# A change to a kernel

A Trainium2 kernel in raw Bass. Each change is traced through the code before it is run; then its result is given, and at the end why.

## The inputs

From the reference program:

~~~python
D_MODEL = 1024
BATCH = 1
SEQ = 512
DEPTH = 2
N_META = 16
N_EVEN = (DEPTH + 1) // 2
N_ODD = DEPTH // 2
S5_WIDTH = D_MODEL // 2
S5_GROUP = 16
S5_GROUPS = S5_WIDTH // S5_GROUP
S5_STATE = 64
S5_DT_MIN = 0.001
S5_DT_MAX = 0.1
SB_HEAD_DIM = 64
SB_WIDTH = D_MODEL // 2
SB_HEADS = SB_WIDTH // SB_HEAD_DIM
SB_BLOCK = 128
HG_WIDTH = D_MODEL
HG_DK = 128
HG_HEADS = HG_WIDTH // HG_DK
HG_DV = HG_WIDTH // HG_HEADS
HG_CHUNK = 64
D_FF = 4 * D_MODEL
IN_AB = S5_WIDTH + 3 * SB_WIDTH
IN_C = 4 * HG_WIDTH
ALPHA = (2.0 * DEPTH) ** 0.25
BETA = (8.0 * DEPTH) ** -0.25
LN_EPS = 1e-5
RMS_EPS = 1e-6
kernel_name = 'hybrid_s5_stickbreak_hgrn2_deepnorm_meta'
~~~

The reference program's inputs, by name, type and shape:

~~~text
x: float32 [1, 512, 1024]
meta: float32 [16, 1024]
w_in_ab: float32 [1, 1024, 2048]
s5_lam_re: float32 [1, 32, 64]
s5_lam_im: float32 [1, 32, 64]
s5_log_dt: float32 [1, 32]
s5_b_re: float32 [1, 32, 64, 16]
s5_b_im: float32 [1, 32, 64, 16]
s5_c_re: float32 [1, 32, 16, 64]
s5_c_im: float32 [1, 32, 16, 64]
s5_d: float32 [1, 32, 16]
s5_w_glu: float32 [1, 512, 512]
s5_b_glu: float32 [1, 512]
w_out_ab: float32 [1, 1024, 1024]
w_in_c: float32 [1, 1024, 4096]
hgrn_gamma: float32 [2, 1024]
hgrn_norm_g: float32 [1, 1024]
w_out_c: float32 [1, 1024, 1024]
ln_mix_g: float32 [2, 1024]
ln_mix_b: float32 [2, 1024]
mlp_w_up: float32 [2, 1024, 4096]
mlp_b_up: float32 [2, 4096]
mlp_w_down: float32 [2, 4096, 1024]
mlp_b_down: float32 [2, 1024]
ln_mlp_g: float32 [2, 1024]
ln_mlp_b: float32 [2, 1024]
~~~

## The kernel

This version passes the check below. Parts that the changes do not touch are left out, as marked.

~~~python
from contextlib import ExitStack
import concourse.bass as bass
from concourse import mybir
ALU = mybir.AluOpType
ACT = mybir.ActivationFunctionType
F32 = mybir.dt.float32
F32R = mybir.dt.float32r
I32 = mybir.dt.int32
P = 128
D = 1024
KC = D // P
SEQ, NMETA = 512, 16
L = SEQ + NMETA
# ... lines 14 to 19 left out
SLOT = 2048
# ... lines 21 to 29 left out
RING = 3
STAGES = {}
def _plan():
    slot = tile = 0
    layer1 = [(f"{w}{p}", 1, n) for p in range(NPAIR) for w, n in (("f", 2), ("q", 2), ("i", NBLK))]
    for name, slots, tiles in [
        ("uqk", 6, 12), ("v", 2, 2 * NBLK), ("glu", 1, 4), ("out_ab", 4, 8),
        *[(f"{w}0{q}", 4, 8) for q in range(4) for w in ("up", "down")],
        *layer1, ("g", 4, 8), ("out_c", 4, 8),
        *[(f"{w}1{q}", 4, 8) for q in range(4) for w in ("up", "down")],
    ]:
        STAGES[name] = (slot, slots, tile, tiles)
# ... lines 42 to 44 left out
NSLOTS = _plan()
TOK = {"q0", "q1", "q2", "q3", "g", "out_c", *[f"{w}1{q}" for q in range(4) for w in ("up", "down")]}
IN_TMP = ["glu", "up00", "down00", "up10", "down10"]
LN_STAGE = ["out_ab", "down03", "out_c", "down13"]
QUADS = [f"up{layer}{q}" for layer in range(2) for q in range(1, 4)]
# ... lines 50 to 52 left out
              (2, 1), (2, 6), (1, 4), (1, 3), (2, 5), (2, 2), (2, 7),
              (3, 1), (3, 6), (2, 4), (2, 3), (3, 2), (3, 7), (3, 5), (3, 4), (3, 3)]
QUAD_BANKS = ((4, 5, 6), (7, 2, 3))
LOW_LN = {STAGES[name][0] + STAGES[name][1] + 2: n for n, name in enumerate(LN_STAGE[:3])}
HALF_OUT = {0: 0, 2: 4}
PIECES = {(0, 6): (0,), (0, 7): (1,), (1, 2): (2,), (1, 4): (3,)}
AFTER = {0: [("up00", 0), ("up00", 1), ("up00", 2), ("up00", 3)],
         1: [("f0", 0), ("f0", 1), ("q0", 0), ("q0", 1)],
         2: [("up10", 0), ("up10", 1), ("up10", 2), ("up10", 3)]}
AHEAD = {"up00": 2, "f0": 1, "q0": 1, "up10": 2}
def tmp_before(name):
    return sum(STAGES[n][3] for n in IN_TMP[:IN_TMP.index(name)])
def _emptied():
    count, table = {"act": 0, "dve": 0}, []
    for name, (_, _, _, tiles) in STAGES.items():
        for t in range(tiles):
            if name in QUADS:
                table.append((None, 0))
                continue
            by = "dve" if name == "glu" or name[0] in "fq" or name in LN_STAGE or name[:4] == "down" and name[5] in "12" else "act"
            count[by] += 1
            table.append((by, count[by]))
    return table
EMPTIED = _emptied()
FREE = 1
X = 4
T0 = (1, 3)
ZB = (4, 5, 6, 7, 0, 1)
GLU = STAGES["glu"][0]
RANK = {GLU: GLU + 1, GLU + 1: GLU}
G = STAGES["g"][0]
LOWS_DMA = [3, 4, 5]
# ... lines 85 to 91 stand in the diff
    return len(done) * (k // 4) + done.index((k % 4, m)) + 1
def rank(c):
    return RANK.get(c, c)
def o_bank(i):
    return 2 + i % 2
def y_used(q):
    return 2 * (q + 1) + FREE
NROWS = 13
BIG = 1.0e30
UNIT_A = 432
UNIT = (UNIT_A, 400, 512)
NUNIT = 6 * NPAIR
GATES = {5: (0, 0), 7: (0, 1), 9: (1, 0), 11: (1, 1), 13: (2, 0), 15: (2, 1), 17: (3, 0), 19: (3, 1)}
GLU_HIGH = [4, 12, 16, 20]
GLU_LOW = [9, 14, 18, 22]
class Chunks:
    def __init__(self, chunks):
        self.chunks = chunks
    def __getitem__(self, key):
        return self.chunks[key[1]]
class Chain:
    def __init__(self, eng, sem):
        self.eng, self.sem, self.count = eng, sem, 0
    def step(self, ins):
        ins.then_inc(self.sem, 1)
        self.count += 1
    def settle(self):
        self.eng.wait_ge(self.sem, self.count)
def trunk(nc, x, meta, w_in_ab, s5_lam_re, s5_lam_im, s5_log_dt, s5_b_re, s5_b_im, s5_c_re, s5_c_im,
          s5_d, s5_w_glu, s5_b_glu, w_out_ab, w_in_c, hgrn_gamma, hgrn_norm_g, w_out_c,
          ln_mix_g, ln_mix_b, mlp_w_up, mlp_b_up, mlp_w_down, mlp_b_down, ln_mlp_g, ln_mlp_b, out):
    with ExitStack() as ctx:
        def sb(name, shape, dt=F32, where=ctx):
            return where.enter_context(nc.sbuf_tensor(name, shape, dt))
        def sem(name):
            return ctx.enter_context(nc.semaphore(name))
# ... lines 128 to 131 left out
        sb("ms_a", [P, 2 * SLOT], F32, ms)
        bt = sb("bt", [P, 2, 2, CH, 4, 32], F32, ms)
        sb("ms_b", [P, 2 * SLOT], F32, ms)
# ... lines 135 to 137 left out
        wh = sb("wh", [P, RING, SLOT], F32R)
        raw_home = ExitStack()
        raw = sb("raw", [P, RING, SLOT], F32, raw_home)
        raw_home.close()
        wl = sb("wl", [P, RING, SLOT], F32R)
# ... lines 143 to 150 left out
        tmq = sb("tmq", [P, 2, L])
# ... lines 152 to 218 left out
        ga, ge = tmq[:, 0, :], tmq[:, 1, :]
        rt = [tmq[:, par, :].rearrange("p (a c) -> p a c", a=4) for par in range(2)]
# ... lines 221 to 282 left out
            return (L - start(name)) // 2
        def part(name, ap, a):
            z_ = start(name) + a * width(name)
            return ap[:, z_:z_ + width(name)]
        def hcols(name, ap):
            return halves(ap[:, start(name):L])
        def halves(ap):
            return ap.rearrange("p (a c) -> p a c", a=2)
        def cols(name, ap):
            return ap[:, NMETA:L] if name in TOK else halves(ap)
        def flat(name, ap):
            return ap[:, NMETA:L] if name in TOK else ap
        def ahead(name, t, a):
            b = 2 * ((STAGES[name][2] + t) % 2)
            if name == "q0":
                return pb[:, b + 1, LH - NMETA:L - NMETA] if a else pb[:, b + 1, 0:LH - NMETA]
            if t < 2:
                return pb[:, b + 4 * a, 0:width(name)]
            bank = (2 - b, b + 1)[t - 2] if a else b + 1
            return pb[:, bank, 0:width(name)]
        def ahead_in(name, ap, a):
            if name == "q0":
                return ap[:, LH:L] if a else ap[:, NMETA:LH]
            return part(name, ap, a)
        def ln_bank(name, b):
            return pb[:, b:b + 2, 0:width(name)]
        def ln_part(name, b, a):
            return pb[:, b + a, 0:width(name)]
        rows_in = sem("rows_in")
        bc_in = sem("bc_in")
        x_in = sem("x_in")
        x_in_2 = sem("x_in_2")
# ... lines 315 to 321 stand in the diff
        w_lo_dma = [sem(f"w_lo_dma_{r}") for r in range(RING)]
        c_copied = sem("c_copied")
        low_self = sem("low_self")
        w_quarter = sem("w_quarter")
        tile_done = sem("tile_done")
        emptied_by = {"act": sem("emptied_act"), "dve": sem("emptied_dve")}
        tmp_free = sem("tmp_free")
        consts = sem("consts")
        att_consts = sem("att_consts")
        act_self = sem("act_self")
        dve_self = sem("dve_self")
        xt_done = sem("xt_done")
        xt_res = sem("xt_res")
        ready = sem("ready")
        xt_hi = sem("xt_hi")
        mix_hi = sem("mix_hi")
        mix_ready = sem("mix_ready")
        hid_ready = sem("hid_ready")
        summed = sem("summed")
        d_summed = sem("d_summed")
        sq_added = sem("sq_added")
        half_done = sem("half_done")
        half_tile = sem("half_tile")
        half_out = sem("half_out")
        ln_s1 = sem("ln_s1")
        ln_s2 = sem("ln_s2")
        s1_squared = sem("s1_squared")
        var_out = sem("var_out")
        guessed = sem("guessed")
        guess_in = sem("guess_in")
        ln_hi = sem("ln_hi")
        ln_mean = sem("ln_mean")
# ... lines 354 to 457 left out
        def s_raw(k, i):
            if k % 2 == 0:
                return sraw[:, i, :]
            return (tmq[:, 1, 0:512], s3raw[:, :], tmp[:, 1, 0:512])[i]
# ... lines 462 to 472 left out
        def free_bank(name, t):
            if name[:4] == "down" and name[5] != "0" and t < 2:
                if t == 1:
                    return c12_out, 4 * QUADS.index("up" + name[4:]) + 4
# ... lines 477 to 484 left out
        halves_of = [slice(0, 64), slice(64, 128)]
# ... lines 486 to 489 left out
        def squares(m):
            return sqs[:, :] if m == 0 else tmq[:, m % 2, :]
        def gain_shift(n, m):
            layer, which = divmod(n, 2)
            g, b = 32 * which + 8 * layer + m, 32 * which + 16 + 8 * layer + m
            return cols_a[:, g:g + 1], cols_a[:, b:b + 1]
        @block.sync
        def _(sp_):
# ... lines 498 to 501 left out
            def load(c, src, kcs=KC):
                if c >= RING:
                    free(c - RING)
                sp_.dma_start(raw[:, c % RING, :].rearrange("p (k n) -> p k n", k=kcs), src).then_inc(w_in[c % RING], 16)
# ... lines 506 to 523 left out
            stream("uqk", w_in_ab[0], skip=3)
            stream("v", w_in_ab[0], col0=1536)
            ab = w_out_ab[0].rearrange("(k p) n -> p k n", p=P)
            load(GLU + 1, ab[:, :, 0:256])
            load(GLU + 2, ab[:, :, 256:512])
            sp_.wait_ge(y_done, 4)
            load(GLU, s5_w_glu[0].rearrange("(k p) n -> p k n", p=P), 4)
            stream("out_ab", w_out_ab[0], skip=2)
            def mlp(layer):
                for q in range(4):
                    stream(f"up{layer}{q}", mlp_w_up[layer], col0=1024 * q)
                    stream(f"down{layer}{q}", mlp_w_down[layer][1024 * q:1024 * (q + 1), :])
            mlp(0)
            for p in range(NPAIR):
                stream(f"f{p}", w_in_c[0], col0=D + 256 * p)
                stream(f"q{p}", w_in_c[0], col0=256 * p)
                stream(f"i{p}", w_in_c[0], col0=2 * D + 256 * p)
            stream("g", w_in_c[0], col0=3 * D)
            stream("out_c", w_out_c[0])
            mlp(1)
            ov = out[0].rearrange("(t p) d -> p t d", p=P)
            sp_.wait_ge(ot_copied_act, 4)
            sp_.dma_start(ov[:, 0:2, :], o_tok[:, 0:2, :]).then_inc(out_sem, 16)
            sp_.wait_ge(ot_copied_act, 5)
            sp_.wait_ge(ot_copied, 1)
            sp_.dma_start(ov[:, 2:4, 0:512], o_tok[:, 2:4, 0:512]).then_inc(out_sem, 16)
            sp_.wait_ge(ot_copied_act, 6)
            sp_.dma_start(ov[:, 2, 512:D], o_tok[:, 2, 512:D]).then_inc(out_sem, 16)
            sp_.wait_ge(ot_copied, 2)
            sp_.dma_start(ov[:, 3, 512:D], o_tok[:, 3, 512:D]).then_inc(out_sem, 16)
            sp_.wait_ge(out_sem, 16 * 4)
        @block.gpsimd
# ... lines 556 to 573 stand in the diff
                               w_in_ab[0].rearrange("(k p) n -> p k n", p=P)[:, :, 256 * c:256 * (c + 1)], accum_op=ALU.add).then_inc(w_lo_dma[c % RING], 16)
            def lows(name):
                s0, slots, _, _ = STAGES[name]
                for j in range(AHEAD.get(name, 0), slots):
                    low(s0 + j + 2)
            def low_piece(c, k):
                pool.wait_ge(w_hi, c + 1)
                q = slice(k * SLOT // 4, (k + 1) * SLOT // 4)
                ins = pool.tensor_tensor(wl[:, c % RING, q], raw[:, c % RING, q], wh[:, c % RING, q].bitcast(F32), ALU.subtract)
                ins.then_inc(w_quarter, 1)
                if k == 3:
                    pool.wait_ge(w_quarter, 4 * (LOW_LN[c] + 1))
                    pool.sem_inc(w_lo, 4)
            def lows_ln(n):
                name = LN_STAGE[n]
                s0, slots, _, tiles = STAGES[name]
                per = tiles // slots
                def add(m):
                    pool.wait_ge(squared, 9 * n + m + 1)
                    pool.wait_ge(sq_added, 6 * n + m - 1)
                    pool.tensor_tensor(flat(name, sqs[:, :]), flat(name, sqs[:, :]), flat(name, squares(m)),
                                       ALU.add).then_inc(sq_added, 1)
                for t in range(KC - 1):
                    if t == 4:
                        for m in range(1, 4):
                            add(m)
                    if t >= 4:
                        add(t)
                    if (t + 1) % per == 0:
                        low(s0 + t // per + 2)
                low(s0 + slots + 1)
                if n < 3:
                    for a in range(2):
                        for m in range(KC):
                            pool.wait_ge(ln_out, 16 * n + 8 * a + m + 1)
                            pool.wait_ge(ln_hi, 16 * n + 8 * a + m + 1)
                            pool.tensor_tensor(part(name, hl[:, m, :], a), part(name, h[:, m, :], a),
                                               part(name, hh[:, m, :].bitcast(F32), a), ALU.subtract).then_inc(ready, 1)
# ... lines 612 to 660 left out
            def gelu_out(i):
# ... lines 662 to 667 left out
                pool.tensor_tensor(in_chunks(hl[:, i, :]), by_token(y), in_chunks(hh[:, i, :].bitcast(F32)),
                                   ALU.subtract).then_inc(y_ready, 1)
# ... lines 670 to 683 left out
            def out_low(i):
                pool.wait_ge(mix_hi, 4 + i + 1)
                pool.tensor_tensor(ml[:, i, 16:L], (bc, lf)[i % 2][:, 16:L], mh[:, i, 16:L].bitcast(F32),
                                   ALU.subtract).then_inc(mix_ready, 1)
# ... lines 688 to 694 left out
        def _(pe):
            def arrived(c):
                if c in LOWS_DMA:
                    pe.wait_ge(w_lo_dma[c % RING], 16 * (LOWS_DMA.index(c) // RING + 1))
                elif c in LOWS_DVE:
                    pe.wait_ge(w_lo_dve, LOWS_DVE.index(c) + 1)
                else:
                    pe.wait_ge(w_lo, 4 * LOWS_POOL.index(c) + 4)
            def products(name, t, c, w0, rh, rl, first, last, hi=True, lo=True):
                lh, ll = wh[:, c % RING, w0:w0 + P], wl[:, c % RING, w0:w0 + P]
# ... lines 705 to 717 left out
            def products_half(name, t, c, w0, rh, rl, a, first, last, hi=True, lo=True):
                lh, ll = wh[:, c % RING, w0:w0 + P], wl[:, c % RING, w0:w0 + P]
# ... lines 720 to 726 left out
            def run(name, rh, rl, ready_=None, order=None, cols_=256, kcs=KC, first=0, between=None, norm=None, free=None, quarters=False, tile=0):
                s0, slots, t0, tiles = STAGES[name]
                per = tiles // slots
                for j in range(first, slots):
                    if not (quarters and j == 0):
                        arrived(s0 + j)
                    for k in range(per):
# ... lines 734 to 738 left out
                        elif t0 + t >= 2:
# ... lines 740 to 773 left out
            def last_square(name, n, a):
                pe.wait_ge(squared, 9 * n + 8 + a)
                ones_half(name, 4, a, mean_w, tmq[:, 1, :], False, True).then_inc(ln_s2, 1)
# ... lines 777 to 793 left out
            def run_after(n):
                tiles = AFTER[n]
                s0 = STAGES[tiles[0][0]][0]
                def part_products(k, a, kc, lo):
                    name, t = tiles[k]
                    c, w0 = s0 + k // 2, kc * 256 + (k % 2) * P
                    lh, ll = wh[:, c % RING, w0:w0 + P], wl[:, c % RING, w0:w0 + P]
# ... lines 801 to 843 left out
            def run_tok(name, starts, pieces=None, middle=None):
                s0, slots, t0, _ = STAGES[name]
                per = len(starts)
                for j in range(slots):
                    c = s0 + j
                    arrived(c)
                    for k, (a, rows) in enumerate(starts):
# ... lines 851 to 854 left out
                        elif c in V16 and k == 2:
# ... lines 856 to 859 left out
                        for kc in range(KC):
                            w = slice(kc * 256, (kc + 1) * 256)
                            pe.matmul(o, hh[:, kc, a:a + rows], wh[:, c % RING, w], start=kc == 0, stop=False)
                            pe.matmul(o, hh[:, kc, a:a + rows], wl[:, c % RING, w], start=False, stop=False)
                            mm = pe.matmul(o, hl[:, kc, a:a + rows], wh[:, c % RING, w], start=False, stop=kc == KC - 1)
# ... lines 865 to 869 left out
            def run_quads(name):
                s0, _, t0, _ = STAGES[name]
                k0 = 4 * QUADS.index(name)
                w = width(name)
                before = f"down{name[2]}{int(name[3]) - 1}"
                def ring(c, kc, col):
                    z_ = slice(kc * 256 + col, kc * 256 + col + P)
                    return wh[:, c % RING, z_], wl[:, c % RING, z_]
                def summed_w(k, i, kc):
                    z_ = slice(kc * P, (kc + 1) * P)
# ... lines 880 to 929 left out
            def mlp(layer, n):
                for q in range(4):
                    if q == 0:
                        run_after(n)
                    else:
                        run_quads(f"up{layer}{q}")
                    seen = 8 * (4 * layer + q)
                    run(f"down{layer}{q}", hidh[layer], hidl[layer], lambda k: (hid_ready, seen + k + 1),
                        order=[1, 0, 3, 2, 5, 4, 7, 6] if q else None, norm=2 * layer + 1 if q == 3 else None)
# ... lines 939 to 966 left out
            rows_of = [slice(32 * p, 32 * p + 32) for p in range(4)]
# ... lines 968 to 1038 left out
            def head(g):
                i, n = divmod(g, 6)
                s, hd = divmod(n, 2)
                return i, n, s, hd, slice(64 * hd, 64 * hd + 64)
# ... lines 1043 to 1066 left out
            def z_pair(j):
# ... lines 1068 to 1070 left out
                elif j == 2:
# ... lines 1072 to 1074 left out
                parts = [[(0, 16, L - P, 512), (16, 160, 384, 384), (160, 432, 256, 256)],
                         [(0, 200, 128, 128), (200, 400, 128, 328)],
                         [(0, 256, 0, NMETA), (256, 512, 0, NMETA + 256)]][s]
                for first, (c0, c1, k0, q0) in enumerate(parts):
# ... lines 1079 to 1085 left out
            def acc(g):
# ... lines 1087 to 1096 left out
                elif s == 1:
# ... lines 1098 to 1105 left out
            def pv_pair(j):
# ... lines 1107 to 1110 left out
                parts = [[(496, 4, 0, 16), (368, 3, 16, 160), (240, 2, 160, 432)], [(112, 1, 0, 400)], [(0, 0, 0, 512)]][s]
                for n, (c0, b, w0_, w1) in enumerate(parts):
# ... lines 1113 to 1187 left out
            def chunk_sums(i):
                vc = slice(i * P, (i + 1) * P)
# ... lines 1190 to 1199 left out
            def head_output(i):
                vc = slice(i * P, (i + 1) * P)
# ... lines 1202 to 1214 left out
            def lead_values(p):
                c = V16[p - 1]
                pe.wait_ge(w_in[c % RING], 16 * (c // RING + 1))
                for kc in range(KC):
                    j = 32 * (kc % 4)
                    mm = pe.matmul(pb[j:j + 32, v16_bank(p), 0:256], h[:, kc, 0:32], raw[:, c % RING, kc * 256:(kc + 1) * 256],
# ... lines 1221 to 1263 left out
                pair(p)
            keys(6)
            run("g", hh, hl, between=in_g)
            s0 = STAGES["out_c"][0]
            arrived(s0)
            pe.wait_ge(*free_bank("out_c", 0))
            for kc in range(KC):
                pe.wait_ge(mix_ready, 4 + kc + 1)
                for k in range(2):
                    mm = products("out_c", k, s0, kc * 256 + k * P, mh[:, kc, :], ml[:, kc, :], kc == 0, kc == KC - 1)
                    if kc == KC - 1:
                        mm.then_inc(tile_done, 1)
            run("out_c", mh, ml, first=1, norm=2)
            mlp(1, 2)
            def turn(kc, t):
                return pe.transpose(pb[:, out_bank(t, kc // 4), (kc % 4) * P:(kc % 4 + 1) * P],
                                    h[:, kc, NMETA + t * P:NMETA + (t + 1) * P], ident[:, :])
            for a in range(2):
                for kc in range(KC):
                    pe.wait_ge(ln_out, 48 + 8 * a + kc + 1)
                    if a and kc == 4:
                        pe.wait_ge(ot_copied_act, 2)
                    for t in (2 * a, 2 * a + 1):
                        mm = turn(kc, t)
                        if kc % 4 == 3:
                            mm.then_inc(ot_done, 1)
                    if a == 0 and kc == 0:
                        last_sum("down13", 3, 1)
                    if a == 0 and kc == 1:
                        last_square("down13", 3, 1)
        @block.scalar
        def _(act):
            me = Chain(act, act_self)
# ... lines 1297 to 1308 stand in the diff
                    act.wait_ge(w_hi, c + 1)
                    act.activation(wl[:, c % RING, :], raw[:, c % RING, :], ACT.Copy, scale=-1.0).then_inc(w_neg, 1)
            def quad_high(k, part_):
                c = QUAD_SLOTS[k]
                wide = raw[:, c % RING, :].rearrange("p (k n) -> p k n", k=KC)
                high_ = wh[:, c % RING, :].rearrange("p (k n) -> p k n", k=KC)
                if part_ == "a1":
                    act.wait_ge(w_in[c % RING], 16 * (c // RING + 1))
                    act.activation(high_[:, :, 0:P], wide[:, :, 0:P], ACT.Copy).then_inc(w_hi_a, 1)
                if part_ == "a2":
                    act.wait_ge(s1_summed, k + 1)
                    act.activation(high_[:, :, P:256], wide[:, :, P:256], ACT.Copy).then_inc(w_hi, 1)
                if part_[0] == "s":
                    i = int(part_[1]) - 2
                    act.wait_ge(s_summed[i], k + 1)
                    act.activation(s_high(k, i), s_raw(k, i), ACT.Copy).then_inc(s_hi[i], 1)
            def run(name, empty, ahead_=None):
                s0, slots, t0, tiles = STAGES[name]
                per = tiles // slots
                for t in range(tiles):
                    if name[:2] == "up" and t in (5, 6):
                        for i in (2 * t - 10, 2 * t - 9):
                            act.wait_ge(t_summed, 4 * int(name[2]) + i + 1)
                            act.activation(tth[:, 4 * i:4 * i + 4, 0:width(name)], traw[:, 4 * i:4 * i + 4, 0:width(name)],
                                           ACT.Copy).then_inc(t_hi, 1)
                    act.wait_ge(tile_done, t0 + t + 1)
                    if ahead_ and t < 4:
                        ahead_(t, 1).then_inc(emptied_by["act"], 1)
                        if t == 3:
                            high(s0 + 3)
                        continue
                    empty(t, dense(name, t), (t0 + t) % 2).then_inc(emptied_by["act"], 1)
                    if t % per == 0 and s0 + t // per + 2 < GLU - 1 or s0 > GLU and (t + 1) % per == 0:
# ... lines 1342 to 1357 left out
            for kc in range(KC):
                act.wait_ge(xt_res, 2 * (kc + 1))
                act.activation(hh[:, kc, :], h[:, kc, :], ACT.Copy).then_inc(xt_hi, 1)
# ... lines 1361 to 1373 left out
            def to_uqk(t, o, par):
                if t < 4:
                    return act.activation(uqk[:, t, :].rearrange("p (j a c) -> p a c j", j=CH, a=2),
                                          o.rearrange("p a (c j) -> p a c j", j=CH), ACT.Copy)
                return act.activation(halves(uqk[:, t, :]), o, ACT.Copy, scale=64.0 ** -0.5 if t // 4 == 1 else 1.0)
            def to_tok(dst, rows=lambda k: P):
                def empty(t, o, par):
                    j, k = divmod(t, NBLK)
                    n = rows(k)
                    return act.activation(dst[0:n, k, j * 256:(j + 1) * 256], pb[0:n, 2 * par, 0:256], ACT.Copy)
# ... lines 1384 to 1389 left out
            def apart(o, x_):
                for g in range(2):
                    ins = act.activation(o[:, :, :, 16 * g:16 * g + 16], x_, ACT.Copy, scale=group[:, g:g + 1])
# ... lines 1393 to 1400 left out
            def b_turned(q):
# ... lines 1402 to 1404 left out
                for ri in range(2):
                    ins = act.activation(btt[:, ri].rearrange("p a b -> p (a b)"), pb[:, T0[ri], :], ACT.Copy)
# ... lines 1407 to 1412 left out
            def decays(q):
                if q >= 2:
                    act.wait_ge(ss_ready, q - 1)
                act.activation(rt[q % 2][:, :, 1:NCH], pt[:, 18, 4 * q:4 * q + 4].unsqueeze(2).broadcast_to([P, 4, NCH - 1]),
                               ACT.Copy).then_inc(decays_ready, 1)
            def take_kt(q):
# ... lines 1419 to 1421 left out
                act.activation(kt[:, q % 2].rearrange("p a b -> p (a b)"), pb[:, 1 if q < 3 else 0, 0:P],
                               ACT.Copy).then_inc(kt_copied, 1)
# ... lines 1424 to 1452 left out
            act.activation(ident_r[:, :], ident[:, :], ACT.Copy).then_inc(mask_r, 1)
            act.activation(hide_r[:, :], hide[:, :], ACT.Copy).then_inc(mask_r, 1)
            act.activation(hide0_r[:, :], hide0[:, :], ACT.Copy).then_inc(mask_r, 1)
# ... lines 1456 to 1482 left out
            def outputs(i):
                act.wait_ge(pv_done, 6 * i + 6)
                act.activation(hh[:, i + 4, 16:L], pb[:, o_bank(i), :], ACT.Copy).then_inc(o_hi, 1)
# ... lines 1486 to 1496 left out
            def glu_high(k):
                q = slice(k * SLOT // 4, (k + 1) * SLOT // 4)
                if k == 0:
                    act.wait_ge(w_in[GLU % RING], 16 * (GLU // RING + 1))
                act.activation(wh[:, GLU % RING, q], raw[:, GLU % RING, q], ACT.Copy).then_inc(glu_hi if k < 3 else w_hi, 1)
# ... lines 1502 to 1504 left out
            for g in range(NUNIT):
# ... lines 1506 to 1515 left out
                if g == 7:
                    act.wait_ge(pv0_done, 1)
                    act.activation(hh[:, 4:8, 0:NMETA], pb[:, 3, 256:256 + 4 * NMETA].rearrange("p (a b) -> p a b", a=4),
                                   ACT.Copy).then_inc(o_hi, 1)
# ... lines 1520 to 1523 left out
                if g in GLU_HIGH:
                    glu_high(GLU_HIGH.index(g))
# ... lines 1526 to 1538 left out
            def gated(m):
                act.wait_ge(glu_out, m + 1)
                act.activation(in_chunks(gh[:, m, :]), by_token(uqk[:, m, :]), ACT.Copy).then_inc(mix_hi, 1)
# ... lines 1542 to 1557 left out
            def ahead_out(layer, t, a):
                name = f"up{layer}0"
                return act.activation(part(name, rel[:, t, :], a), ahead(name, t, a), ACT.Relu,
                                      bias=cols_a[:, 64 + 32 * layer + t:65 + 32 * layer + t])
            def run_ln(n):
# ... lines 1563 to 1574 left out
                def last_square(a):
                    act.wait_ge(centred, 13 * n + 12 + a)
                    act.wait_ge(sq_added, 6 * n + 5)
                    act.activation(part(name, tmq[:, 1, :], a), part(name, h[:, 7, :], a), ACT.Square).then_inc(squared, 1)
# ... lines 1579 to 1581 left out
                def guess(a):
                    guess_inv_sqrt(part(name, total[:, :], a), part(name, tmq[:, 0, :], a), var_out, 2 * n + 1 + a)
                for t in range(KC - 1):
                    if t == 4:
                        act.wait_ge(summed, n + 1)
                        act.activation(flat(name, tmq_r[:, 0, :]), flat(name, total[:, :]), ACT.Copy).then_inc(guess_in, 1)
# ... lines 1588 to 1632 left out
            def copy_out(t, g):
                act.wait_ge(ot_done, {(0, 0): 1, (1, 0): 2, (0, 1): 3, (1, 1): 4, (2, 0): 5, (2, 1): 7}[t, g])
                act.activation(o_tok[:, t, 512 * g:512 * (g + 1)], pb[:, out_bank(t, g), :], ACT.Copy).then_inc(ot_copied_act, 1)
            run_ln(0)
            def down(layer, q):
                name = f"down{layer}{q}"
                s0, _, t0, tiles = STAGES[name]
                k = 4 * QUADS.index(f"up{layer}{q + 1}")
                empty = into_tmp(name, ACT.Identity, lambda t: cols_b[:, 32 + 8 * layer + t:32 + 8 * layer + t + 1]) if q == 0 else None
# ... lines 1642 to 1657 left out
            def run_quads(name):
                s0 = STAGES[name][0]
                k0 = 4 * QUADS.index(name)
                c0 = 64 + 32 * int(name[2]) + 8 * int(name[3])
                w = width(name)
                def m1_copy(j):
# ... lines 1664 to 1667 left out
                    act.activation(m1_home(k, w), pb[:, QUAD_BANKS[j % 2][0], 0:w], ACT.Copy).then_inc(m1_out, 1)
# ... lines 1669 to 1712 left out
            def mlp(layer):
                c0 = 64 + 32 * layer
                run(f"up{layer}0", into_tmp(f"up{layer}0", ACT.Relu, lambda t: cols_a[:, c0 + t:c0 + t + 1]),
                    lambda t, a: ahead_out(layer, t, a))
                for q in range(3):
                    down(layer, q)
                    run_quads(f"up{layer}{q + 1}")
                run_ln(2 * layer + 1)
# ... lines 1721 to 1732 left out
            def f_decay(n):
                act.wait_ge(f_b, n + 1)
                act.activation(qd[:, n, :], bc[:, :], ACT.Exp).then_inc(f_exp, 1)
                act.activation(tmq[:, n % 2, :], bc[:, :], ACT.Exp, scale=-1.0).then_inc(f_exp, 1)
            def take_k(i):
                act.wait_ge(k_turned, i + 1)
                act.activation(kdt[0:LEAD, 0, :], pb[0:LEAD, 6, 0:P], ACT.Copy).then_inc(kdt_ready, 1)
                act.activation(kdt[:, 1:4, :], pb[:, 4, 0:3 * P].rearrange("p (a b) -> p a b", a=3), ACT.Copy).then_inc(kdt_ready, 1)
                act.activation(kdt[0:64, 4, :], pb[0:64, 4, 3 * P:4 * P], ACT.Copy).then_inc(kdt_ready, 1)
            def take_o(i):
# ... lines 1743 to 1745 left out
                act.activation(total[:, 16:L], pb[:, 5, :], ACT.Copy).then_inc(o_out, 1)
            def guess(i):
                guess_inv_sqrt(sg[:, 16:L], rg[:, 16:L], ms_out, i + 1)
            def take_v(p, k):
                if p and k == 0:
                    act.wait_ge(v16_done, p)
                    act.activation(v1[:, 0, p * 256:(p + 1) * 256], pb[:, v16_bank(p), 0:256], ACT.Copy).then_inc(emptied_by["act"], 1)
# ... lines 1753 to 1755 left out
                act.activation(v1[0:n, k, p * 256:(p + 1) * 256], dense(f"q{p}", k + 2)[0:n, 0:256],
                               ACT.Copy).then_inc(emptied_by["act"], 1)
            f_gate(0)
            take_v(0, 0)
            f_decay(0)
            take_v(0, 1)
            f_gate(1)
            high(STAGES["f0"][0] + 3)
            take_v(0, 2)
            f_decay(1)
            take_v(0, 3)
            take_v(0, 4)
            high(STAGES["f0"][0] + 4)
            for p in range(1, NPAIR):
                a, b = 2 * p - 2, 2 * p - 1
                s0 = STAGES[f"f{p}"][0]
                take_k(a)
                take_v(p, 0)
                f_gate(2 * p)
                f_decay(2 * p)
                high(s0 + 2)
                f_gate(2 * p + 1)
                take_o(a)
                f_decay(2 * p + 1)
                guess(a)
                high(s0 + 3)
                take_k(b)
                take_v(p, 1)
                take_o(b)
                take_v(p, 2)
                take_v(p, 3)
                guess(b)
                take_v(p, 4)
                high(s0 + 4)
            def take_g(n):
                act.wait_ge(tile_done, STAGES["g"][2] + n + 1)
# ... lines 1792 to 1803 stand in the diff
                act.wait_ge(ho, i + 1)
                act.activation(mh[:, i, 16:L], (bc, lf)[i % 2][:, 16:L], ACT.Copy).then_inc(mix_hi, 1)
# ... lines 1806 to 1811 stand in the diff
                    take_k(7)
                g_sigmoid(n)
                if n % 2 and n != 5:
                    high(G + n // 2 + 2)
                if n == 1:
                    take_o(6)
                    guess(6)
                if n == 4:
                    take_o(7)
                    guess(7)
                    high(G + 4)
            out_high(7)
            run_ln(2)
            mlp(1)
        @block.vector
        def _(dve):
            me = Chain(dve, dve_self)
            lo = Chain(dve, low_self)
            TT, TS, STT = dve.tensor_tensor, dve.tensor_scalar, dve.scalar_tensor_tensor
            def wait_tile(name, t):
                dve.wait_ge(*emptied(name, t))
            dve.memset(lin_b[:, :], 0.0).then_inc(rows_set, 1)
            dve.sem_inc(tmp_free, 2)
            dve.sem_inc(s5_y, FREE)
            def first_low(k):
                dve.wait_ge(w_hi, 1)
                q = slice(k * SLOT // 4, (k + 1) * SLOT // 4)
                TT(wl[:, 0, q], raw[:, 0, q], wh[:, 0, q].bitcast(F32), ALU.subtract).then_inc(w_first, 1)
            for kc in range(KC + 1):
                if kc < KC:
                    b = 4 + 2 * (kc % 2)
                    dve.wait_ge(xt_done, kc + 1)
# ... lines 1844 to 1847 left out
                if kc >= 1:
                    dve.wait_ge(xt_res, 2 * kc)
                    dve.wait_ge(xt_hi, kc)
                    TT(hl[:, kc - 1, :], h[:, kc - 1, :], hh[:, kc - 1, :].bitcast(F32), ALU.subtract).then_inc(ready, 1)
# ... lines 1852 to 1862 left out
            def low_piece(c, k, of):
                q = slice(k * SLOT // of, (k + 1) * SLOT // of)
                if c == GLU and k < 3:
                    dve.wait_ge(glu_hi, k + 1)
                elif k == 0 or c == GLU:
                    dve.wait_ge(w_hi, rank(c) + 1)
                ins = TT(wl[:, c % RING, q], raw[:, c % RING, q], wh[:, c % RING, q].bitcast(F32), ALU.subtract)
# ... lines 1870 to 1885 left out
            step(TT(lbp[:, 1, :], g0, lbp[:, 0, :], ALU.subtract))
            step(TT(lbp[:, 2, :], g1, lbp[:, 0, :], ALU.subtract))
# ... lines 1888 to 1891 left out
            step(TS(T(4), T(4), MAGIC, None, ALU.subtract))
# ... lines 1893 to 1904 left out
            step(TT(lbp[:, 5, :], lbp[:, 5, :], lbp[:, 1, :], ALU.subtract))
# ... lines 1906 to 1923 left out
            step(TT(T(15), T(15), T(14), ALU.subtract))
# ... lines 1925 to 1930 left out
            for k, a, b in [(2, 1, 1), (3, 2, 1), (4, 2, 2)]:
                step(TT(T(16), PR(a), PR(b), ALU.mult))
                step(TT(T(17), PI(a), PI(b), ALU.mult))
                step(TT(PR(k), T(16), T(17), ALU.subtract))
# ... lines 1935 to 1955 left out
            me.step(TT(bb[:, 0], u1, u2, ALU.subtract))
            step(TT(bb[:, 1], u3, u4, ALU.add))
            def powers_times(o, k1, srcr, srci, neg, done, between=None):
# ... lines 1959 to 1963 left out
                step(TT(o[:, 0], o[:, 0], t, ALU.subtract))
# ... lines 1965 to 1968 left out
                if neg:
                    line1 = o[:, 1].rearrange("p a b c -> p (a b c)")
                    STT(line1, line1, -1.0, t.rearrange("p a b c -> p (a b c)"), ALU.mult, ALU.subtract).then_inc(done, 1)
# ... lines 1972 to 1990 left out
            while n < NCH:
# ... lines 1992 to 1996 left out
                step(TT(er[:, :, n:n + m], a_, b_, ALU.subtract))
# ... lines 1998 to 2003 left out
                if n < NCH:
# ... lines 2005 to 2007 left out
                    me.step(TT(ew[:, 0, :], ew[:, 2, :], ew[:, 3, :], ALU.subtract))
# ... lines 2009 to 2023 left out
            for q in range(4):
# ... lines 2025 to 2033 left out
                step(TT(vc, vc, vd, ALU.subtract))
# ... lines 2035 to 2041 left out
                step(TT(sr, va, vc, ALU.subtract))
# ... lines 2043 to 2067 left out
            def outputs_low(i):
                dve.wait_ge(o_hi, i + 2)
                TT(hl[:, i + 4, 16:L], pb[:, o_bank(i), :], hh[:, i + 4, 16:L].bitcast(F32),
                   ALU.subtract).then_inc(o_evac, 1)
# ... lines 2072 to 2075 left out
            for g in range(NUNIT):
# ... lines 2077 to 2087 left out
                if g == 7:
                    dve.wait_ge(o_hi, 1)
                    TT(hl[:, 4:8, 0:NMETA], pb[:, 3, 256:256 + 4 * NMETA].rearrange("p (a b) -> p a b", a=4),
                       hh[:, 4:8, 0:NMETA].bitcast(F32), ALU.subtract).then_inc(o_evac, 1)
# ... lines 2092 to 2095 left out
                if g in GLU_LOW:
                    low_piece(GLU, GLU_LOW.index(g), 4)
            outputs_low(NPAIR - 1)
            t0 = STAGES["glu"][2]
            for m in range(6):
# ... lines 2101 to 2110 left out
                if m >= 2:
                    n = m - 2
                    dve.wait_ge(mix_hi, n + 1)
                    TT(in_chunks(gl[:, n, :]), by_token(uqk[:, n, :]), in_chunks(gh[:, n, :].bitcast(F32)),
                       ALU.subtract).then_inc(mix_ready, 1)
            def quad_sums(k, which):
                c = QUAD_SLOTS[k]
                wide = raw[:, c % RING, :].rearrange("p (k n) -> p k n", k=KC)
                a11, a12, a21, a22 = wide[:, 0:4, 0:P], wide[:, 4:8, 0:P], wide[:, 0:4, P:256], wide[:, 4:8, P:256]
                s2, s3, s4 = (s_raw(k, i).rearrange("p (k n) -> p k n", k=4) for i in range(3))
                if which == "s123":
                    dve.wait_ge(w_in[c % RING], 16 * (c // RING + 1))
# ... lines 2123 to 2135 left out
            def quad_low(k, part_):
                c = QUAD_SLOTS[k]
                wide = raw[:, c % RING, :].rearrange("p (k n) -> p k n", k=KC)
                high_ = wh[:, c % RING, :].rearrange("p (k n) -> p k n", k=KC)
                low_ = wl[:, c % RING, :].rearrange("p (k n) -> p k n", k=KC)
                if part_ == "a1":
                    dve.wait_ge(w_hi_a, k + 1)
                    dve.wait_ge(s_summed[2], k + 1)
                    TT(low_[:, :, 0:P], wide[:, :, 0:P], high_[:, :, 0:P].bitcast(F32), ALU.subtract).then_inc(a1_lo, 1)
                if part_ == "a2":
                    dve.wait_ge(w_hi, rank(c) + 1)
                    dve.wait_ge(s_summed[0], k + 1)
                    TT(low_[:, :, P:256], wide[:, :, P:256], high_[:, :, P:256].bitcast(F32), ALU.subtract).then_inc(a2_lo, 1)
                if part_[0] == "s":
                    i = int(part_[1]) - 2
                    dve.wait_ge(s_hi[i], k + 1)
                    TT(s_low(k, i), s_raw(k, i), s_high(k, i).bitcast(F32), ALU.subtract).then_inc(s_lo[i], 1)
            def x_sums(name):
# ... lines 2154 to 2158 left out
                TT(r1, b11, b12, ALU.subtract).then_inc(t_summed, 1)
                dve.wait_ge(t_summed, 4 * int(name[2]) + 1)
                STT(r2, r1, -1.0, b22, ALU.mult, ALU.subtract).then_inc(t_summed, 1)
                TT(t3, b22, b12, ALU.subtract).then_inc(t_summed, 1)
                dve.wait_ge(t_summed, 4 * int(name[2]) + 2)
                STT(t4, r2, -1.0, b21, ALU.mult, ALU.subtract).then_inc(t_summed, 1)
            def x_low(name, i):
                w = width(name)
                dve.wait_ge(t_hi, 4 * int(name[2]) + i + 1)
                TT(ttl[:, 4 * i:4 * i + 4, 0:w], traw[:, 4 * i:4 * i + 4, 0:w], tth[:, 4 * i:4 * i + 4, 0:w].bitcast(F32),
                   ALU.subtract).then_inc(t_lo, 1)
            def residual(layer, q):
                name = f"down{layer}{q}"
                _, _, t0, tiles = STAGES[name]
                k = 4 * QUADS.index(f"up{layer}{q + 1}")
                for t in range(tiles):
# ... lines 2175 to 2182 left out
                    if q == 0 and t < 4:
                        x_low(f"up{layer}0", t)
# ... lines 2185 to 2198 left out
            def run_quads(name):
                s0 = STAGES[name][0]
                k0 = 4 * QUADS.index(name)
# ... lines 2202 to 2229 left out
                def hid_low(j, row):
# ... lines 2231 to 2233 left out
                    TT(low_, flat(name, y_rows(k, row)), high_.bitcast(F32), ALU.subtract).then_inc(hid_ready, 1)
# ... lines 2235 to 2268 left out
            def layer_norm(n, scale):
# ... lines 2270 to 2287 left out
                for m in range(4):
                    TT(hm(m), hm(m), ln_bank(name, 4), ALU.subtract).then_inc(centred, 1)
                for m in range(4, KC):
                    STT(hm(m), hm(m), scale, ln_bank(name, 4), ALU.mult, ALU.subtract).then_inc(centred, 1)
# ... lines 2292 to 2312 left out
                def variance(a):
                    dve.wait_ge(s1_squared, 2 * n + 1 + a)
                    dve.wait_ge(ln_s2, 2 * n + 1 + a)
                    STT(part(name, total[:, :], a), ln_part(name, 4, a), LN_EPS, part(name, total[:, :], a), ALU.add,
                        ALU.subtract).then_inc(var_out, 1)
                def settle_mean(m, a):
                    hp = part(name, h[:, m, :], a)
                    me.step(TT(hp, hp, ln_part(name, 6, a), ALU.subtract))
                def root(a):
                    inv_sqrt(part(name, tmq[:, 0, :], a), part(name, total[:, :], a), part(name, tmq[:, 1, :], a),
# ... lines 2323 to 2353 left out
            def hidden(name):
                t0 = STAGES[name][2]
                freed = 2 + tmp_before(name)
                for t in range(8):
# ... lines 2358 to 2362 left out
                    a = flat(name, tmq[:, par, :])
# ... lines 2364 to 2370 left out
                    TT(low_, a, high_.bitcast(F32), ALU.subtract).then_inc(hid_ready, 1)
            def mlp(layer):
                hidden(f"up{layer}0")
                low(STAGES[f"up{layer}0"][0] + 5)
                for q in range(3):
                    residual(layer, q)
                    run_quads(f"up{layer}{q + 1}")
                layer_norm(2 * layer + 1, 1.0)
# ... lines 2379 to 2405 left out
            def f_keys(n):
                dve.wait_ge(f_exp, n * 2 + 2)
                me.settle()
                TT(kd[:, n, :], tmp[:, n % 2, :], tmq[:, n % 2, :], ALU.mult).then_inc(f_kd, 1)
# ... lines 2410 to 2436 left out
            def take_ms(i):
                dve.wait_ge(ms_done, i + 1)
                TS(sg[:, 16:L], pb[:, 4, :], RMS_EPS, None, ALU.add).then_inc(ms_out, 1)
# ... lines 2440 to 2444 left out
            def g_clamp(n):
                dve.wait_ge(*emptied("g", n))
                TS(tmq[:, n % 2, 16:L], tmp[:, n % 2, 16:L], -GATE_MAX, None, ALU.max).then_inc(g_clamped, 1)
            def gate(n):
                e = tmq[:, n % 2, 16:L]
                dve.wait_ge(g_gate, n + 1)
                TT(e, e, tmp[:, n % 2, 16:L], ALU.mult).then_inc(g_prod, 1)
                dve.wait_ge(g_prod, n + 1)
                dve.wait_ge(normed, n + 1)
                if n >= 2:
                    dve.wait_ge(mix_ready, 4 + n - 1)
                STT((bc, lf)[n % 2][:, 16:L], on[:, n, 16:L], cols_b[:, 72 + n:73 + n], e, ALU.mult, ALU.mult).then_inc(ho, 1)
            clamp(0)
            clamp(1)
            for n in range(2):
                f_scan(n)
                f_keys(n)
                q_decayed(n)
            dve.wait_ge(consts, 6)
            for p in range(1, NPAIR):
                a, b = 2 * p - 2, 2 * p - 1
                mask_scores(a)
                clamp(2 * p)
                states(a)
                f_scan(2 * p)
                f_keys(2 * p)
                clamp(2 * p + 1)
                f_scan(2 * p + 1)
                take_ms(a)
                f_keys(2 * p + 1)
                q_decayed(2 * p)
                finish(a)
                mask_scores(b)
                q_decayed(2 * p + 1)
                states(b)
# ... lines 2480 to 2493 stand in the diff
                    finish(6)
                    low(G + 2)
                if n == 3:
                    low(G + 3)
                if n == 4:
                    take_ms(7)
                    finish(7)
                    low(G + 4)
                if n == 7:
                    low(G + 5)
            layer_norm(2, ALPHA)
            mlp(1)
            for g in range(2):
                dve.wait_ge(ot_done, 6 + 2 * g)
                dve.tensor_copy(o_tok[:, 3, 512 * g:512 * (g + 1)], pb[:, out_bank(3, g), :]).then_inc(ot_copied, 1)
_INS = ['x', 'meta', 'w_in_ab', 's5_lam_re', 's5_lam_im', 's5_log_dt', 's5_b_re', 's5_b_im', 's5_c_re', 's5_c_im',
        's5_d', 's5_w_glu', 's5_b_glu', 'w_out_ab', 'w_in_c', 'hgrn_gamma', 'hgrn_norm_g', 'w_out_c',
        'ln_mix_g', 'ln_mix_b', 'mlp_w_up', 'mlp_b_up', 'mlp_w_down', 'mlp_b_down', 'ln_mlp_g', 'ln_mlp_b']
def kernel(**inputs):
    import numpy as _np
    import concourse.bacc as _bacc
    from concourse import mybir as _mybir
    from concourse.bass_utils import run_bass_kernel_spmd as _run
    nc = _bacc.Bacc("TRN2", target_bir_lowering=False, num_devices=1)
    arrays, args = {}, []
    for name in _INS:
        a = _np.ascontiguousarray(inputs[name])
        arrays[f"in_{name}"] = a
        args.append(nc.dram_tensor(f"in_{name}", a.shape, _mybir.dt.from_np(a.dtype), kind="ExternalInput").ap())
    args.append(nc.dram_tensor("out_h", (1, SEQ, D), F32, kind="ExternalOutput").ap())
    trunk(nc, *args)
    r = _run(nc, [arrays], core_ids=[0])
    return r.results[0]["out_h"]
~~~

## The check

Each version is built for the chip and then run in the instruction-level simulator with its race detector on. The run must end, and the outputs must be finite and agree with the reference within bounds. A version can fail by a data race, a semaphore race, a deadlock, NaN or inf, wrong values, a read of memory that it has not written, or a refusal by the build. The simulator fills memory that was never written with NaN and refuses most reads of bytes that still belong to an earlier tile. The race detector takes semaphore waits and drains, with what follows from them, as order. Queue order serves between TensorE's matmuls and transposes, except in the row-tile case below; on another engine it does not order a compute instruction's write after an earlier compute instruction's read, whatever the distance. It also counts as data races, when nothing orders them, two engines on one PSUM bank and 32-partition quadrant, reads included; two matmuls from different row tiles of one tiling mode into one bank and quadrant; and two Pool instructions in which different Q7 cores both read or both write the same 16 partitions, the cores being counted from each operand's start partition. A wait on an engine's compute instruction covers its earlier compute instructions. Most reads of SBUF or PSUM bytes last written under another tensor's name are refused, padding included.

## Change 1, to the kernel above

~~~diff
--- before.py
+++ after.py
@@ -85,7 +85,7 @@
 LOWS_DVE = [1, 2, 6, 7, GLU + 1, GLU, *[STAGES[f"down0{q}"][0] + j for q in range(4) for j in range(2)],
             *range(G + 2, G + 6), *[STAGES[f"down1{q}"][0] + j for q in range(4) for j in range(2)]]
 LOWS_POOL = [c for c in range(NSLOTS) if c and c not in LOWS_DVE and c not in LOWS_DMA and c not in QUAD_SLOTS]
-EARLY_HIGH = [STAGES[f"up{layer}0"][0] + 3 for layer in range(2)]
+QUARTER_LOWS = range(STAGES["q1"][0], G + 2)
 V16 = [STAGES[f"i{p}"][0] for p in range(1, NPAIR)]
 def products_before(k, m):
     done = [o for o in QUAD_ORDER if o[1] != 3]
@@ -315,7 +315,6 @@
         w_in = [sem(f"w_in_{r}") for r in range(RING)]
         w_hi = sem("w_hi")
         w_lo = sem("w_lo")
-        hi_quarter = sem("hi_quarter")
         w_lo_dve = sem("w_lo_dve")
         w_first = sem("w_first")
         w_neg = sem("w_neg")
@@ -556,18 +555,14 @@
         def _(pool):
             def low(c):
                 if c in LOWS_POOL:
-                    if c not in EARLY_HIGH:
-                        pool.wait_ge(w_hi, rank(c) + 1)
+                    pool.wait_ge(w_hi, rank(c) + 1)
                     if c in V16:
                         pool.wait_ge(v16_done, V16.index(c) + 1)
-                    for k in range(4):
-                        q = slice(k * SLOT // 4, (k + 1) * SLOT // 4)
-                        if c in EARLY_HIGH and k < 3:
-                            pool.wait_ge(hi_quarter, 3 * EARLY_HIGH.index(c) + k + 1)
-                        elif c in EARLY_HIGH:
-                            pool.wait_ge(w_hi, rank(c) + 1)
+                    parts = 4 if c in QUARTER_LOWS else 1
+                    for k in range(parts):
+                        q = slice(k * SLOT // parts, (k + 1) * SLOT // parts)
                         pool.tensor_tensor(wl[:, c % RING, q], raw[:, c % RING, q], wh[:, c % RING, q].bitcast(F32),
-                                           ALU.subtract).then_inc(w_lo, 1)
+                                           ALU.subtract).then_inc(w_lo, 4 // parts)
             def low_dma(c):
                 pool.wait_ge(w_neg, LOWS_DMA.index(c) + 1)
                 pool.dma_start(wl[:, c % RING, :].rearrange("p (k n) -> p k n", k=KC),
@@ -1297,12 +1292,7 @@
             exp_ln = "natural_log_exp_and_others"
             act.preload_act_table_set(exp_ln)
             def high(c):
-                if c in EARLY_HIGH:
-                    act.wait_ge(w_in[c % RING], 16 * (c // RING + 1))
-                    for k in range(4):
-                        q = slice(k * SLOT // 4, (k + 1) * SLOT // 4)
-                        act.activation(wh[:, c % RING, q], raw[:, c % RING, q], ACT.Copy).then_inc(hi_quarter if k < 3 else w_hi, 1)
-                elif c < NSLOTS:
+                if c < NSLOTS:
                     act.wait_ge(w_in[c % RING], 16 * (c // RING + 1))
                     act.activation(wh[:, c % RING, :], raw[:, c % RING, :], ACT.Copy).then_inc(w_hi, 1)
                 if c in LOWS_DMA:
@@ -1792,12 +1782,14 @@
                 if n >= 2:
                     act.wait_ge(g_prod, n - 1)
                 act.activation(tmp[:, n % 2, 16:L], dense("g", n), ACT.Copy).then_inc(emptied_by["act"], 1)
-            def g_sigmoid(n):
+            def g_softplus(n):
                 e = tmq[:, n % 2, 16:L]
                 act.wait_ge(g_clamped, n + 1)
                 me.step(act.activation(e, e, ACT.Exp, scale=-1.0))
                 me.settle()
                 me.step(act.activation(e, e, ACT.Ln, bias=1.0))
+            def g_sigmoid(n):
+                e = tmq[:, n % 2, 16:L]
                 me.settle()
                 act.activation(e, e, ACT.Exp, scale=-1.0).then_inc(g_gate, 1)
             def out_high(i):
@@ -1806,6 +1798,7 @@
             take_k(6)
             for n in range(8):
                 take_g(n)
+                g_softplus(n)
                 if n >= 1:
                     out_high(n - 1)
                 if n == 2:
@@ -2480,14 +2473,16 @@
                 take_ms(b)
                 finish(b)
             mask_scores(6)
+            g_clamp(0)
             for n in range(8):
-                g_clamp(n)
                 if n == 0:
                     states(6)
                 if n == 2:
                     mask_scores(7)
                 if n == 3:
                     states(7)
+                if n < 7:
+                    g_clamp(n + 1)
                 gate(n)
                 if n == 1:
                     take_ms(6)
~~~

### Trace

1. The hunks in order:
 - Constants: `EARLY_HIGH` goes. `QUARTER_LOWS = range(STAGES["q1"][0], G + 2)` arrives.
 - Semaphores: `hi_quarter` goes.
 - Pool `low(c)`: one or four subtractions over `wl`/`raw`/`wh` slot `c % RING`, `w_lo` raised by `4 // parts`, always behind `w_hi`.
 - Scalar `high(c)`: one full copy raw to wh for each slot, one `w_hi`.
 - Scalar g gate: `g_sigmoid` splits into `g_softplus` (Exp, Ln on `tmq[:, n % 2, 16:L]`) and `g_sigmoid` (last Exp). `g_softplus(n)` goes before `out_high(n - 1)`.
 - Vector g loop: `g_clamp(0)` before the loop, and `g_clamp(n + 1)` before `gate(n)`. Semaphores involved: `emptied_act`, `g_clamped`, `g_gate`, `g_prod`, `ho`.

2. Low parts. For c outside `QUARTER_LOWS`, `parts = 1`, so q = slice(0, 2048) and one instruction adds 4. Inside the range, four instructions of 512 columns add 1 each. `arrived` waits `w_lo` for `4 * LOWS_POOL.index(c) + 4`. Each slot still contributes 4, as does `pool.sem_inc(w_lo, 4)` in `low_piece`. A wait for an intermediate value would be met only later than before, after the whole slot, so it stays safe. The total per slot closes.

3. Is an increment of 4 on a compute instruction allowed? The Trainium skill's overview says that compute semaphores go by 1. The printed lines elsewhere add 4 and 2 only through `sem_inc`. Nothing printed shows the builder refusing `then_inc(w_lo, 4)` on a Pool instruction, and nothing printed shows it accepting one. This remains a small build risk.

4. Early highs. The slots `up00 + 3` and `up10 + 3` formerly raised `hi_quarter` three times and `w_hi` once. Now they raise `w_hi` once through the common branch, so the `w_hi` count for later slots is unchanged. Pool's `low` waits `rank(c) + 1` before any read of `wh`. The removed waits on `hi_quarter` are the only printed ones, and their removal goes with the removed increments. This closes.

5. Scalar chain in the g gate. `g_softplus(n)` waits `g_clamped` for n + 1, runs Exp with `me.step`, settles, and runs Ln with `me.step`. `g_sigmoid(n)` begins with `me.settle()`, so the Ln result is complete before the last Exp reads `e`. The `out_high(n - 1)` between them writes `mh` from `bc` or `lf`, and `e` is not touched. This closes.

6. Does `g_clamp(n + 1)`, moved ahead of `gate(n)`, overwrite `tmq[:, (n + 1) % 2]` while `gate(n - 1)` still reads it? Vector queue order does not cover a write after an earlier read. `g_clamp(n + 1)` waits `*emptied("g", n + 1)`, which `take_g(n + 1)` raises. On Scalar that follows `out_high(n - 1)`, which waits `ho` for n. That increment comes from the final `STT` of `gate(n - 1)`. For n = 1, `g_clamp(2)` writes parity 0 after `take_g(2)`, which follows `out_high(0)` and `ho` >= 1, the last read by `gate(0)`. No race here.

7. That order now depends on `take_g(n + 1)` being reachable before `gate(n)`. Trip n = 0: Vector has run `g_clamp(0)`, runs `states(6)`, then `g_clamp(1)`, which waits for `take_g(1)`. Scalar runs `take_k(6)`, `take_g(0)`, `g_softplus(0)` (`g_clamped` >= 1, supplied) and `g_sigmoid(0)`, then `take_g(1)`, which has no `g_prod` wait at n = 1. Vector passes `g_clamp(1)` and goes on to `gate(0)`. On the printed lines this trip has no cycle.

8. Trip n = 1. Scalar runs `take_g(1)`, `g_softplus(1)` (`g_clamped` >= 2, supplied by `g_clamp(1)`), `out_high(0)` (`ho` >= 1, supplied by `gate(0)`) and `g_sigmoid(1)`. Then `high(G + 2)`, and `if n == 1: take_o(6)`, `guess(6)`. Only after those does Scalar reach `take_g(2)`.

9. What does `guess(6)` need? It calls `guess_inv_sqrt(sg[:, 16:L], rg[:, 16:L], ms_out, i + 1)` with `ms_out` and 7. The body is left out, but a semaphore and a count are its last arguments, and `sg` is what `take_ms` writes under `.then_inc(ms_out, 1)`. The pair loop calls `take_ms(a)` and `take_ms(b)` for p = 1, 2, 3, so `ms_out` stands at 6. The seventh increment is `take_ms(6)`, on Vector under `if n == 1`, after `gate(1)`.

10. Vector at n = 1 now runs `g_clamp(2)` first, then `gate(1)`, then `take_ms(6)`. `g_clamp(2)` waits `*emptied("g", 2)`. In `_emptied` the name "g" is neither "glu" nor starts with f or q, is not in `LN_STAGE` and is not a down stage, so tile 2 of g belongs to "act". Its count is the increment of `take_g(2)`: `act.activation(tmp[:, n % 2, 16:L], dense("g", n), ACT.Copy).then_inc(emptied_by["act"], 1)`. Could another increment supply the count? The table counts each act tile once in stage order, so the counts of g tiles 0 and 1 are used up before it, and the `out_c` stage comes later.

11. The cycle is then: Vector `g_clamp(2)` waits for Scalar `take_g(2)`. Scalar `take_g(2)` stands behind `guess(6)`, which waits for `ms_out` 7. `ms_out` 7 comes from Vector `take_ms(6)`, behind `g_clamp(2)`. Neither queue can pass its wait. In the version before, `g_clamp(2)` stood at the head of trip 2, after `take_ms(6)`, so Scalar got its seventh `ms_out` without it.

12. Could the cycle open if `take_ms(6)` had been done by another line? The printed Vector code calls it only there, and `finish(6)` follows it. The same shape repeats at n = 4: Scalar `guess(7)` comes before `take_g(5)`, Vector `g_clamp(5)` comes before `take_ms(7)`.

13. Remaining trips. At n = 2, `take_k(7)` waits `k_turned` from PE, and Vector does `mask_scores(7)` before `g_clamp(3)`, so nothing is reversed there. At n = 7 the guard `n < 7` avoids a ninth clamp, so eight clamps meet eight `g_clamped` waits. These places close.

14. Weighing: the increment of 4 is only a possible refusal. The reuse of `tmq` and the lows are ordered. The wait cycle between `g_clamp(2)`, `take_g(2)`, `guess(6)` and `take_ms(6)` does not depend on timing and occurs on every schedule, subject only to `guess_inv_sqrt` waiting on the semaphore it is given. The forecast is that Scalar and Vector stop in the g stage at n = 1, and the run never ends.

Verdict before the run: it deadlocks (chance of passing: 3 in 100).

### Result

The version deadlocked.

~~~text
DeadlockException: Deadlock detected!
simulate(): machine quiescent with 16 timeline(s) still parked — deadlock:
  Core 0: DVE waits for ACT, ACT waits for DVE.
  Core 0: DVE is stuck at I-14654 (TensorScalarPtr, kernel.py:2440): emptied_act (Sem119) i
~~~

## Trying a fix

Steps 8 to 11 found this. The stuck Vector TensorScalarPtr at kernel.py:2440 is `g_clamp`, waiting on `emptied_act` (Sem119); the message is cut before the count and names no Scalar line. Step 12's repeat at n = 4 needs the same repair: `take_ms` before the next clamp.

~~~diff
--- before.py
+++ after.py
@@ -2482,5 +2482,5 @@
                 if n == 3:
                     states(7)
-                if n < 7:
+                if n < 7 and n not in (1, 4):
                     g_clamp(n + 1)
                 gate(n)
@@ -2495,4 +2495,6 @@
                     finish(7)
                     low(G + 4)
+                if n in (1, 4):
+                    g_clamp(n + 1)
                 if n == 7:
                     low(G + 5)
~~~

`take_ms(6)` and `take_ms(7)` again precede clamps 2 and 5, so both guesses can finish before `take_g(2)` and `take_g(5)`. The other trips keep the early clamp, and eight clamps remain. Each early clamp still follows `ho` through `take_g`, and its g slot's low part is issued in time. The left-out `in_g` order on PE could hide another cycle, and a later race could appear, but the printed waits make a pass likely. Chance of passing: 87 in 100.

The patched version passed the check.

The pass confirms that the wait cycle is gone in both trips; the patched version was not run on a chip. It cures the fault and gives up the early clamp in trips 1 and 4, keeping five of seven; no run tested the two trips apart. "Each early clamp still follows `ho`" is false for `g_clamp(1)`: it precedes `gate(0)`, the first to raise `ho`, and no earlier gate reads its half. The worry over PE rested on the left-out `in_g`.

## Why change 1 failed

The deciding rule comes from the code: two in-order queues stop for good when each holds the other's awaited increment behind its own wait. Before the change, `take_ms(6)` and `take_ms(7)` stood ahead of the clamps of trips 2 and 5, which protected these lines. A chip would be harmed too (not run): the Trainium skill's page on debugging hangs lists an unsatisfiable set of semaphore waits as a cause of hangs.

The trace in hindsight. The forecast was right, and by the real cause. Steps 8 to 11 decided it, and step 12 found the second cycle at n = 4. Step 9 rested on the left-out body of `guess_inv_sqrt`, and step 10 on the left-out `emptied`. The message bears out the second. The pass fits the first without isolating `ms_out`, since the patched version also puts `gate`, `finish` and `low` ahead of those two clamps. Step 3's doubt about adding 4 on a Pool instruction is settled as far as build and simulator go: the failing version was built and the patched version keeps the line.

To carry over. When a wait is moved earlier on one engine's queue, list every increment it now precedes, and check whether the awaited engine needs one of them, directly or through another engine, before it reaches the awaited instruction, in every trip and above all in the special-cased ones.
